# A change to a kernel

A Trainium2 kernel in raw Bass for eight cores. Each change is traced through the code before it is run; then its result is given, and at the end why.

## The inputs

From the reference program:

~~~python
D_MODEL = 1024
BATCH = 32
SEQ = 2048
DEPTH = 1
POOL_WIDTH = D_MODEL // 2
POOL_WINDOWS = (2, 4, 8, 16)
POOL_GROUP = POOL_WIDTH // len(POOL_WINDOWS)
N_HEADS = 8
HEAD_DIM = 64
N_KV_GROUPS = 2
HEADS_PER_GROUP = N_HEADS // N_KV_GROUPS
ATTN_WIDTH = N_HEADS * HEAD_DIM
KV_WIDTH = N_KV_GROUPS * HEAD_DIM
CMP_BLOCK = 32
CMP_STRIDE = 16
CMP_HIDDEN = 256
SEL_BLOCK = 64
N_SELECT = 8
WINDOW = 512
Q_CHUNK = 64
N_BRANCH = 3
IN_WIDTH = POOL_WIDTH + ATTN_WIDTH + 6 * KV_WIDTH + N_BRANCH * N_HEADS + 2 * D_MODEL
N_GROUPS = 4
EXPERTS_PER_GROUP = 8
N_EXPERTS = N_GROUPS * EXPERTS_PER_GROUP
TOP_K_IN_GROUP = 2
EXPERT_FF = 512
EPS = 1e-6
NEG = -1e30
FORCE_SCORE = 1e4
kernel_name = 'hybrid_pool_nsa_hmoe_block'
def setup_inputs(seed: int = 0) -> dict:
    key = jax.random.key(seed)
    ks = jax.random.split(key, 26)
    L, D, f32 = DEPTH, D_MODEL, jnp.float32
    nrm = lambda k, shape: jax.random.normal(k, shape, f32)
    lin = lambda k, shape, fan: nrm(k, shape) * fan ** -0.5
    return {
        'x': nrm(ks[0], (BATCH, SEQ, D)),
        'c': nrm(ks[1], (BATCH, D)),
        'ada_w': 0.5 * lin(ks[2], (L, D, 6 * D), D),
        'ada_b': 0.02 * nrm(ks[3], (L, 6 * D)),
        'norm1_g': 1.0 + 0.02 * nrm(ks[4], (L, D)),
        'w_in': lin(ks[5], (L, D, IN_WIDTH), D),
        'pool_w': lin(ks[6], (L, len(POOL_WINDOWS), POOL_GROUP, POOL_GROUP), POOL_GROUP),
        'pool_scale': 1.0 + 0.1 * nrm(ks[7], (L, POOL_WIDTH)),
        'cmp_pos': 0.02 * nrm(ks[8], (L, 2, CMP_BLOCK, HEAD_DIM)),
        'cmp_w1': lin(ks[9], (L, 2, CMP_BLOCK * HEAD_DIM, CMP_HIDDEN), CMP_BLOCK * HEAD_DIM),
        'cmp_b1': 0.02 * nrm(ks[10], (L, 2, CMP_HIDDEN)),
        'cmp_w2': lin(ks[11], (L, 2, CMP_HIDDEN, HEAD_DIM), CMP_HIDDEN),
        'w_up_pool': lin(ks[12], (L, POOL_WIDTH, D), POOL_WIDTH),
        'w_up_attn': lin(ks[13], (L, ATTN_WIDTH, D), ATTN_WIDTH),
        'w_out': lin(ks[14], (L, D, D), D),
        'norm2_g': 1.0 + 0.02 * nrm(ks[15], (L, D)),
        'router_g_w': lin(ks[16], (L, D, N_GROUPS), D),
        'router_g_b': 0.01 * nrm(ks[17], (L, N_GROUPS)),
        'router_e_w': lin(ks[18], (L, D, N_EXPERTS), D),
        'router_e_b': 0.01 * nrm(ks[19], (L, N_EXPERTS)),
        'exp_w_gate': lin(ks[20], (L, N_EXPERTS, D, EXPERT_FF), D),
        'exp_w_up': lin(ks[21], (L, N_EXPERTS, D, EXPERT_FF), D),
        'exp_w_down': lin(ks[22], (L, N_EXPERTS, EXPERT_FF, D), EXPERT_FF),
        'final_g': 1.0 + 0.02 * nrm(ks[23], (D,)),
    }
~~~

## The kernel

This version passes the check below. Parts that the changes do not touch are left out, as marked.

~~~python
import numpy as np
from contextlib import ExitStack
import concourse.bass as bass
import concourse.mybir as mybir
from concourse.bass_utils import run_bass_kernel_spmd
F32 = mybir.dt.float32
BF16 = mybir.dt.bfloat16
U8 = mybir.dt.uint8
I32 = mybir.dt.int32
U32 = mybir.dt.uint32
AF = mybir.ActivationFunctionType
ALU = mybir.AluOpType
AX = mybir.AxisListType
D = 1024
S = 2048
NCORES = 8
# ... lines 17 to 23 left out
class Prog:
# ... lines 25 to 49 left out
    def emit(self, eng, fn, reads=(), writes=(), sem=None):
        if self.plan:
            return
        is_dma = sem is not None
        if not is_dma:
            sem = 'c_' + eng
            inc = 1
        else:
            self.sem(sem)
            inc = 16
        waits = {}
        def need(dep, raw):
            s, v, e, d = dep
            if (not d) and e == eng and eng == 'pe':
                return
            if d and is_dma and (not raw) and s == sem:
                return
            if self.known[eng].get(s, 0) >= v:
                return
            waits[s] = max(waits.get(s, 0), v)
        for r in reads:
            k = self._key(r)
            if k in self.lastw:
                need(self.lastw[k], True)
        for w in writes:
            k = self._key(w)
            if k in self.lastw:
                need(self.lastw[k], False)
            for dep in self.readers.get(k, {}).values():
                need(dep, False)
        for s, v in waits.items():
            self.known[eng][s] = v
        self.semcount[sem] += inc
        tick = self.semcount[sem]
        me = (sem, tick, eng, is_dma)
        self.ops[eng].append((list(waits.items()), fn, sem, inc))
        for r in reads:
            k = self._key(r)
            self.readers.setdefault(k, {})[(eng, sem)] = me
        for w in writes:
            k = self._key(w)
            self.lastw[k] = me
            self.readers[k] = {}
# ... lines 93 to 95 left out
        for eng in self.ENGS:
# ... lines 97 to 105 left out
    def fence(self, eng, keys):
# ... lines 107 to 109 left out
        for k in keys:
# ... lines 111 to 114 left out
            for s, v, e, d in deps:
                if self.known[eng].get(s, 0) < v:
                    waits[s] = max(waits.get(s, 0), v)
# ... lines 118 to 121 left out
    def run(self):
        nc = self.nc
        P = self
# ... lines 125 to 147 left out
class Ring:
    def __init__(self, P, slots):
        self.P = P
# ... lines 151 to 157 left out
    def get(self, loader):
        i = self.idx
        self.idx += 1
        if self.P.plan:
            self.seq.append(loader)
            return i, self.slots[i % NR]
        self.top_up()
        assert self.loaded > i, ("ring too many live chunks", i)
        return i, self.slots[i % NR]
    def done(self, i):
        if self.P.plan:
            return
        self.dead.add(i)
        self.top_up()
# ... lines 172 to 182 left out
def build(nseq):
    nc = bass.Bass("TRN2", target_bir_lowering=False)
    ntok = nseq * S
    def din(name, shape, dt=F32):
        return nc.dram_tensor(name, list(shape), dt, kind="ExternalInput").ap()
    x_d = din("x", [ntok, D])
    cT_d = din("cT", [128, 8, nseq])
    adaw_d = din("ada_wc", [24, 128, 2048])
    adabT_d = din("adabT", [128, 48])
    adabr_d = din("adab_r", [nseq, 4 * D])
    n2gr_d = din("n2g_r", [nseq, D])
    n1g_d = din("n1g", [128, 8])
    fgbc_d = din("fg_bc", [128, D])
    wch_d = din("wch", [NCH, 128, SLOT])
    poolw_d = din("pool_w_r", [128, 4, 128])
    psc_d = din("pscT", [128, 4])
    posT_d = din("posT", [128, 2, 16])
# ... lines 200 to 205 stand in the diff
    maskD_d = din("maskD", [128, 128])
    maskW_d = din("maskW", [128, 128])
    maskC_d = din("maskC", [128, 16, 128])
    e40_d = din("e40", [64, 2560])
    ptcur_d = din("ptcur", [128, 4, 128])
    ptfirst_d = din("ptfirst", [128, 4, 128])
    ptprev_d = din("ptprev", [128, 4, 128])
    ovl_d = din("ovl1", [128, 33])
    selv_d = din("selvalid", [128, 16, 32])
    selb_d = din("selbias", [128, 16, 32])
    tri_d = din("tri", [128, 128])
    tri32_d = din("tri32", [128, 32, 32])
    ebase_d = din("ebase", [128, 32])
    codes_d = din("codes", [128, 2, ntok // 128])
    thr_d = din("thr", [128, ntok // 128])
    brow_d = din("brow", [128, 2])
    wfirst_d = din("wfirst", [128, 12])
    y_d = nc.dram_tensor("y", [ntok, D], F32, kind="ExternalOutput").ap()
    NT = ntok // 128
    NB = 2 * NT + NEXP - 1
    NS = -(-NB // NL)
    NBR = NL * NS
    assert NBR <= 256
    ROWS = NEXP * NT + 256
    WB = 128 * 24576
    x1_d = nc.dram_tensor("x1s", [ntok, D], F32).ap()
    h2_d = nc.dram_tensor("h2s", [ntok, D], BF16).ap()
    yk_d = nc.dram_tensor("yks", [2 * ntok, D], F32).ap()
    wsc_d = nc.dram_tensor("wsc", [NEXP * WB], U8).ap()
# ... lines 235 to 240 stand in the diff
        def sb(name, shape, dt, stack=es):
            uniq[0] += 1
            return stack.enter_context(nc.sbuf_tensor(f"{name}_u{uniq[0]}", list(shape), dt))
        identb = sb("identb", [128, 128], BF16)
        identf = sb("identf_s", [128, 128], F32)
        wk = sb("wk", [128, NT, 2], F32)
# ... lines 247 to 249 left out
        codes = sb("codes_s", [128, 2, nseq * 16], F32)
        slotu = [sb(f'slotu{i}', [128, 8], U32) for i in range(2)]
        thr = sb("thr", [128, nseq * 16], F32)
        banks = [es.enter_context(nc.psum_tensor(f"bank{i}", [128, 512], F32)) for i in range(6)]
        ACCA = es.enter_context(nc.psum_tensor("ACCA", [128, 512], F32))
        ACCB = es.enter_context(nc.psum_tensor("ACCB", [128, 512], F32))
        R = Ring(P, [])
# ... lines 257 to 259 left out
        def PS():
            b = banks[P.nbank % 6]
# ... lines 262 to 264 left out
        def PSY():
            pools['y'] += 1
            return banks[4 + pools['y'] % 2]
        def PSA():
            pools['a'] += 1
            return banks[pools['a'] % 3]
        def PSD():
            pools['d'] += 1
            return banks[3 + pools['d'] % 3]
        def MM(out, lhsT, rhs, start=True, stop=True, rd=(), wr=()):
            P.emit('pe', lambda e: e.matmul(out, lhsT, rhs, start=start, stop=stop, skip_group_check=True), rd, wr)
        def TR(out, in_, ident, rd=(), wr=()):
            P.emit('pe', lambda e: e.transpose(out, in_, ident), rd, wr)
        def ACT(out, in_, func, rd=(), wr=(), **kw):
            P.emit('act', lambda e: e.activation(out=out, in_=in_, func=func, **kw), rd, wr)
        def ACOPY(out, in_, rd=(), wr=()):
            P.emit('act', lambda e: e.copy(out=out, in_=in_), rd, wr)
# ... lines 282 to 286 left out
        def TT(out, in0, in1, op, rd=(), wr=(), eng='dve'):
            P.emit(eng, lambda e: e.tensor_tensor(out=out, in0=in0, in1=in1, op=op), rd, wr)
        def STT(out, in0, scalar, in1, op0, op1, rd=(), wr=()):
            P.emit('dve', lambda e: e.scalar_tensor_tensor(out=out, in0=in0, scalar=scalar, in1=in1, op0=op0, op1=op1), rd, wr)
        def CP(out, in_, rd=(), wr=(), eng='dve'):
            P.emit(eng, lambda e: e.tensor_copy(out=out, in_=in_), rd, wr)
        def DMA(eng, out, in_, sem, rd=(), wr=()):
            P.emit(eng, lambda e: e.dma_start(out=out, in_=in_), rd, wr, sem=sem)
        def plainchunk(src, n):
            def loader(slot, si):
                DMA('pool', slot[:, 0:n], src[:, 0:n], f'ring{si}', (), [slot])
            return loader
        def wstream(c):
            n = 1120 if c in (2, 11) else 1536 if c >= 15 else 2048
            def loader(slot, si):
                if c not in stored:
                    stored.add(c)
                    DMA('pool', slot[:, 0:n], wch_d[c][:, 0:n], f'ring{si}', (), [slot])
                    DMA('sp', wst_d[c][:, 0:n], slot[:, 0:n], f'wst{si}', [slot], [('wst', c)])
                else:
                    DMA('sp', slot[:, 0:n], wst_d[c][:, 0:n], f'ringh{si}', [('wst', c)], [slot])
            return loader
        def V3(ap2d, a):
            return ap2d.rearrange("p (a b) -> p a b", a=a)
        def phase_a(ph):
            def a(name, shape, dt):
                return sb(name, shape, dt, ph)
# ... lines 314 to 318 left out
            ptprev = a("ptprev_s", [128, 4, 128], BF16)
            selvalid = a("selvalid_s", [128, 16, 32], BF16)
            selbiasc = a("selbias_s", [128, 16, 32], BF16)
            modT = a("modT", [128, 16, nseq], F32)
            s1T = a("s1T", [128, 8, nseq], F32)
            poolw = a("poolw_s", [128, 4, 128], BF16)
# ... lines 325 to 332 stand in the diff
            wfirst = a("wfirst_s", [128, 12], F32)
            g1bc = a("g1bc", [128, D], F32)
            s2bc = a("s2bc", [128, D], F32)
            sh2bc = a("sh2bc", [128, D], F32)
            ksr = [a(f"ksr{g}", [128, 2560], BF16) for g in range(2)]
            kwr = [a(f"kwr{g}", [128, 1536], BF16) for g in range(2)]
# ... lines 339 to 351 left out
            mixT = a("mixT", [128, 8, 512], BF16)
# ... lines 353 to 362 left out
            tmp4 = a('tmp4', [128, 2, 4, 32], F32)
            psc = a('psc', [128, 2, 32], F32)
            score = a('score', [128, 2, 32], F32)
            m8 = a('m8', [128, 2, 8], F32)
            selb = a('selb', [128, 2, 64], BF16)
            den = a('den', [128, 3, 2, 4], F32)
            coef = a('coef', [128, 3, 2, 4], F32)
            oattn = [a('oattn', [128, 512], BF16)] * 2
# ... lines 371 to 377 stand in the diff
            mhalf = a("mhalf", [128, 1], F32)
            rv2 = a("rv2", [128, 4], F32)
            ss2 = a("ss2", [128, 4], F32)
            lgs = [a(f'lg{i}', [128, 4, 36], F32) for i in range(2)]
            sm = a('sm', [128, 8, 4], F32)
            goh = a('goh', [128, 4, 4], F32)
            eg = a('eg', [128, 4, 4], F32)
            lesel = a('lesel', [128, 4, 8], F32)
            t8 = a('t8', [128, 4, 8], F32)
            o8 = a('o8', [128, 2, 4, 8], F32)
# ... lines 388 to 400 stand in the diff
            mrow = [h2t[0:nseq, :], s2bc[0:nseq, :]]
            brw = [x2[i][0:nseq, :] for i in range(2)]
            n2row = g1bc[0:nseq, :]
            def MS(ap, v, t):
                P.emit('dve', lambda e: e.memset(ap, v), (), [t])
# ... lines 406 to 413 left out
                MS(t[:], 1.0, t)
            DMA('pool', cT[:], cT_d, 'l_cT', (), [cT])
            DMA('pool', identb[:], identf_d, 'l_idb', (), [identb])
            for c in range(NR):
                R.warm(c)
# ... lines 419 to 425 stand in the diff
            late = [(posT, posT_d), (ptcur, ptcur_d), (ptfirst, ptfirst_d), (ptprev, ptprev_d), (poolw, poolw_d), (w2sb, w2r_d),
                    (maskD, maskD_d), (maskW, maskW_d), (selvalid, selv_d), (selbiasc, selb_d), (tri, tri_d)]
            for n_, (dst, src) in enumerate(late):
                DMA('pool', dst[:], src, f'lt{n_}', (), [dst])
            for p in range(2):
                for g in range(2):
                    DMA('pool', vcaug[p][:, g, 64:97], ovl_d, f'lo{p}{g}', (), [vcaug[p]])
            for m in range(5):
                o_ = m * 512
                DMA('pool', ksr[0][64:128, o_:o_ + 512], e40_d[:, o_:o_ + 512], f'le0{m}', (), [('ks', 0, m)])
                DMA('pool', ksr[1][0:64, o_:o_ + 512], e40_d[:, o_:o_ + 512], f'le1{m}', (), [('ks', 1, m)])
            def adac(j):
                return plainchunk(adaw_d[j], 2048)
            for j in range(8):
                ci, w = R.get(adac(j))
                wv = V3(w[:, 0:2048], 8)
                bk = PS()
                for fc in range(2):
                    for k in range(8):
                        MM(bk[:, fc * nseq:(fc + 1) * nseq], wv[:, k, fc * 128:(fc + 1) * 128], cT[:, k, :],
                           start=(k == 0), stop=(k == 7), rd=[w, cT], wr=[bk])
                R.done(ci)
                TT(modT[:, 2 * j:2 * j + 2, :], V3(bk[:, 0:2 * nseq], 2),
                   adabT[:, 2 * j:2 * j + 2].unsqueeze(2).broadcast_to([128, 2, nseq]), ALU.add, rd=[bk, adabT], wr=[modT])
# ... lines 450 to 455 stand in the diff
                P.emit('dve', lambda e: e.tensor_copy(out=base[1][:, 4, :], in_=ebase[:]), [ebase], [base[1]])
                MS(fill[:], PAD, fill)
# ... lines 458 to 463 stand in the diff
                    for q in range(4):
                        ci, w = R.get(adac(8 + q4 * 4 + q))
                        wv = V3(w[:, 0:2048], 8)
                        for k in range(8):
                            MM(bk[0:nseq, 0:256], cT[:, k, :], wv[:, k, :], start=(k == 0), stop=(k == 7), rd=[w, cT], wr=[bk])
                        R.done(ci)
                        cs = slice(q * 256, q * 256 + 256)
                        TT(mr[:, cs], bk[0:nseq, 0:256], br[:, cs], ALU.add, rd=[bk, br], wr=[mr])
                        yield 1.0
                    if q4 == 0:
                        TS(mr, mr, 0.5, None, ALU.mult, rd=[mr], wr=[mr])
# ... lines 475 to 481 stand in the diff
                for q in range(2):
                    casts.append((wsc3[e_][:, q * 12288:(q + 1) * 12288].bitcast(BF16), eall_d[e_][:, q * 6144:(q + 1) * 6144]))
            ncast = [0]
            def cast_some(n):
                for _ in range(n):
                    if ncast[0] < len(casts):
                        dst, src = casts[ncast[0]]
                        DMA('pool', dst, src, f'cast{ncast[0] % 6}', (), [('wsc', ncast[0])])
                        ncast[0] += 1
            def WC(c):
                return R.get(wstream(c))
            def mmcost(n):
                return max(n, 64) * 0.00043
            def d1_load(si, i):
                r0 = si * 512 + i * 128
                DMA('sp', xs[i % 2][:], x_d[r0:r0 + 128, :], f'xl{i % 2}', (), [xs[i % 2]])
            def gap(x):
                return ('gap', x)
# ... lines 500 to 508 left out
            def d1n3(si, pr):
                for j in range(2):
                    i = 2 * pr + j
                    TS(xn[j][:], xs[j][:], rv[:, i:i + 1], None, ALU.mult, rd=[xs[j], (rv.name, i)], wr=[xn[j]])
                    if pr == 0:
                        d1_load(si, i + 2)
            def d1(si, pre):
                b, st = divmod(si, 4)
                p = si % 2
# ... lines 518 to 522 left out
                for pr in range(2):
# ... lines 524 to 532 left out
                    for h in range(2):
# ... lines 534 to 538 left out
                        for c in range(4):
                            cc = 4 * h + c
                            o_, i_ = h1T[:, cc, pr * 256:(pr + 1) * 256], tv[h][:, c * 256:(c + 1) * 256]
# ... lines 542 to 579 left out
                for hp in range(2):
                    ca, w = WC(3 + hp)
                    wv = V3(w[:, 0:2048], 8)
# ... lines 583 to 593 left out
                for hp in range(2):
                    ca, w = WC(5 + hp)
                    wv = V3(w[:, 0:2048], 8)
                    for h2 in range(2):
# ... lines 598 to 601 left out
                        if hp == 0:
                            for g in range(2):
                                s_ = V3(bk[64 * g:64 * g + 64, :], 32)
                                ACOPY(KG[h2][0:64, 1:33, g, :], s_, rd=[bk], wr=[KG[h2]])
                                CP(KG[h2][64:128, 0:32, g, :], s_, rd=[bk], wr=[KG[h2]])
                        else:
                            kr, nm, m = (ksr, 'ks', 5) if h2 == 0 else (kwr, 'kw', 3)
                            o_ = (si % m) * 512
# ... lines 610 to 613 left out
                for g in range(4):
                    bk = PSY()
                    gs = slice(g * 128, (g + 1) * 128)
# ... lines 617 to 649 left out
                for kv in range(2):
# ... lines 651 to 655 left out
                    for qd in range(2):
                        ca, w = WC(7 + 2 * kv + qd)
                        wv = V3(w[:, 0:2048], 8)
# ... lines 659 to 681 left out
                    X, Y = xg_[:, :, :, 0:nb], tg_[:, :, :, 0:nb]
# ... lines 683 to 706 left out
            def att(si, ms):
# ... lines 708 to 794 left out
                for i in range(4):
# ... lines 796 to 822 left out
                    def S_(t):
                        br, g, kj, first, last = tasks[t]
# ... lines 825 to 827 left out
                        if br == 'win':
                            o_ = (sj % 3) * 512 + (kj % 4) * 128
                            MM(V3(bk[:, :], 4), kwr[g][:, o_:o_ + 128], rq_(g, i), rd=[('kw', g, sj % 3), (qz[g].name, i)], wr=[bk])
                        else:
                            o_ = (sj % 5) * 512 + (kj % 4) * 128
                            MM(V3(bk[:, :], 4), ksr[g][:, o_:o_ + 128], rq_(g, i), rd=[('ks', g, sj % 5), (qz[g].name, i)], wr=[bk])
                    def E_(t):
                        br, g, kj, first, last = tasks[t]
# ... lines 836 to 842 left out
                    def V_(t):
                        br, g, kj, first, last = tasks[t]
# ... lines 845 to 850 left out
                        for hh in range(4):
                            MM(accb[:, hh * 65:(hh + 1) * 65], pt[:, hh * 128:(hh + 1) * 128], va,
                               start=(first and hh == 0), stop=last, rd=[pt, key], wr=[accb])
                        if last:
                            dst = owin if br == 'win' else osel
                            ACOPY(dst[:, g].rearrange("p a b -> p (a b)"), accb[:, 0:260], rd=[accb], wr=[dst])
# ... lines 857 to 880 left out
            def d2_pre(si):
                for i in range(2):
                    r0 = si * 512 + i * 128
                    DMA('sp', x2[i % 2][:], x_d[r0:r0 + 128, :], f'x2l{i % 2}', (), [x2[i % 2]])
            def gates(si, nxt):
                b, st = divmod(si, 4)
                p = si % 2
                h1T = h1Ts[p]
                hk = [(h1T.name, 0), (h1T.name, 1)]
# ... lines 890 to 895 stand in the diff
                ns = 0
                for side in range(2):
                    srcT = ypl[p] if side == 0 else oaT[p]
                    sk_ = [(srcT.name, g) for g in range(4)] if side == 0 else [srcT]
                    for dc in range(8):
                        cm, wm = WC(15 + side * 8 + dc)
                        bkg = PSD()
                        for k in range(8):
                            MM(bkg[:, :], wm[:, k * 128:(k + 1) * 128], h1T[:, k, :], start=(k == 0), stop=(k == 7), rd=[wm] + hk, wr=[bkg])
                            yield mmcost(512)
                        sg_ = sigh[:, ns % 2, :]
                        sk = ('sig', ns % 2)
# ... lines 908 to 912 left out
                        for kc in range(4):
                            MM(bka[:, :], wm[:, 1024 + kc * 128:1152 + kc * 128], srcT[:, kc, :], start=(kc == 0), stop=(kc == 3),
                               rd=[wm] + sk_, wr=[bka])
                            yield mmcost(512)
                        if side == 0:
                            STT(mixT[:, dc, :], sg_, 1.0, bka[:, :], ALU.add, ALU.mult, rd=[sk, bka], wr=[mixT])
                        else:
                            STT(sg_, sg_, 1.0, bka[:, :], ALU.add, ALU.mult, rd=[sk, bka], wr=[sk])
                            TT(mixT[:, dc, :], sg_, mixT[:, dc, :], ALU.add, rd=[sk, mixT], wr=[mixT])
                        R.done(cm)
                    if side == 0:
                        d2_pre(si)
            def outpost(si, last):
# ... lines 926 to 946 stand in the diff
                    hb = hbs[i % 2]
                    ACT(hb[:], t[:], AF.Square, rd=[t], wr=[hb, (ss2.name, i)], accum_out=ss2[:, i:i + 1])
                    yield gap(1.0)
                    TS(rv2[:, i:i + 1], ss2[:, i:i + 1], 1.0 / D, EPS, ALU.mult, ALU.add, rd=[(ss2.name, i)], wr=[(rv2.name, i)])
                    TT(rv2[:, i:i + 1], rv2[:, i:i + 1], mhalf[:], ALU.pow, rd=[(rv2.name, i), mhalf], wr=[(rv2.name, i)], eng='pool')
                    yield gap(1.0)
# ... lines 953 to 985 stand in the diff
                def red(out, in_, op, rd, wr):
                    P.emit('dve', lambda e: e.tensor_reduce(out=out, in_=in_, axis=AX.X, op=op), rd, wr)
                def b3(ap2, n):
                    return ap2.unsqueeze(2).broadcast_to([128, 4, n])
                def wf(a0, n):
                    return wfirst[:, a0:a0 + n].unsqueeze(1).broadcast_to([128, 4, n])
                L4 = lg[:, :, 0:4]
                gmax, gsum, gp_, mm, m0, m1, ed, w0 = [sm[:, q, :] for q in range(8)]
                red(gmax, L4, ALU.max, [lg], [sm])
                TT(eg[:], L4, b3(gmax, 4), ALU.subtract, rd=[lg, sm], wr=[eg])
                TT(goh[:], L4, b3(gmax, 4), ALU.is_equal, rd=[lg, sm], wr=[goh])
                ACT(eg[:], eg[:], AF.Exp, rd=[eg], wr=[eg])
                yield 1
                TT(goh[:], goh[:], wf(8, 4), ALU.mult, rd=[goh, wfirst], wr=[goh])
                red(mm, goh[:], ALU.max, [goh], [sm])
                TT(goh[:], goh[:], b3(mm, 4), ALU.is_equal, rd=[goh, sm], wr=[goh])
                yield 1
                red(gsum, eg[:], ALU.add, [eg], [sm])
                P.emit('dve', lambda e: e.reciprocal(out=gp_, in_=gsum), [sm], [sm])
                TT(lesel[:], lg[:, :, 4:12], b3(goh[:, :, 0], 8), ALU.mult, rd=[lg, goh], wr=[lesel])
                yield 1
                for g in range(1, 4):
                    TT(t8[:], lg[:, :, 4 + 8 * g:12 + 8 * g], b3(goh[:, :, g], 8), ALU.mult, rd=[lg, goh], wr=[t8])
                    TT(lesel[:], lesel[:], t8[:], ALU.add, rd=[lesel, t8], wr=[lesel])
                    yield 1
                for k, mk in enumerate([m0, m1]):
                    red(mk, lesel[:], ALU.max, [lesel], [sm])
                    TT(t8[:], lesel[:], b3(mk, 8), ALU.is_equal, rd=[lesel, sm], wr=[t8])
                    TT(t8[:], t8[:], wf(0, 8), ALU.mult, rd=[t8, wfirst], wr=[t8])
                    yield 1
                    red(mm, t8[:], ALU.max, [t8], [sm])
                    TT(o8[:, k], t8[:], b3(mm, 8), ALU.is_equal, rd=[t8, sm], wr=[o8])
                    if k == 0:
                        STT(lesel[:], o8[:, 0], -1e30, lesel[:], ALU.mult, ALU.add, rd=[o8, lesel], wr=[lesel])
                    yield 1
                TT(ed, m1, m0, ALU.subtract, rd=[sm], wr=[sm])
# ... lines 1022 to 1024 left out
                P.emit('dve', lambda e: e.reciprocal(out=w0, in_=w0), [sm], [sm])
                TT(w0, w0, gp_, ALU.mult, rd=[sm], wr=[sm])
                yield 1
                j0 = gst * 4
                CP(wk[:, j0:j0 + 4, 0], w0, rd=[sm], wr=[wk])
                TT(wk[:, j0:j0 + 4, 1], ed, w0, ALU.mult, rd=[sm], wr=[wk])
                yield 1
                for k in range(2):
                    TT(OH[:, k].rearrange("p t (g e) -> p t g e", g=4), goh[:].unsqueeze(3).broadcast_to([128, 4, 4, 8]),
                       o8[:, k].unsqueeze(2).broadcast_to([128, 4, 4, 8]), ALU.mult, rd=[goh, o8], wr=[OH])
                TT(Ab[:], OH[:, 0], OH[:, 1], ALU.add, rd=[OH], wr=[Ab])
# ... lines 1036 to 1038 left out
                MM(bk[:, 0:128], tri[:], Ab[:].rearrange("p t e -> p (t e)"), rd=[tri, Ab], wr=[bk])
                MM(bk[:, 128:256], onesb[:], Ab[:].rearrange("p t e -> p (t e)"), rd=[onesb, Ab], wr=[bk])
                bs, bp = base[gst % 2], base[(gst + 1) % 2]
                CP(bs[:, 0, :], bp[:, 4, :], rd=[bp], wr=[bs])
                for t in range(4):
                    TT(bs[:, t + 1, :], bs[:, t, :], bk[:, 128 + 32 * t:160 + 32 * t], ALU.add, rd=[bs, bk], wr=[bs])
# ... lines 1045 to 1052 stand in the diff
                yield 1
                yield 1
                idflat = idt_d.rearrange("r (c o) -> (r c) o", o=1)
                for k in range(2):
                    for i in range(4):
                        P.emit('pool', lambda e, k=k, i=i: e.indirect_dma_start(
                            out=idflat, out_offset=bass.IndirectOffsetOnAxis(ap=su[:, k * 4 + i:k * 4 + i + 1], axis=0),
                            in_=codes[:, k, j0 + i:j0 + i + 1], in_offset=None),
                            [su, codes] + ([('idt', 'fill', f) for f in range(ROWS // 128)] if gst == 0 else []),
                            [('idt', gst, k, i)], sem=f'sc{gst % 2}')
# ... lines 1063 to 1065 left out
            def par(key, gs):
                tot = [totals.get((key, n)) for n in range(len(gs))]
                if None in tot:
                    for n, g in enumerate(gs):
# ... lines 1070 to 1075 left out
                acc_ = [0.0] * len(gs)
                live = [True] * len(gs)
                while any(live):
                    fr = [acc_[n] / max(tot[n], 1e-9) if live[n] else 2.0 for n in range(len(gs))]
                    n = fr.index(min(fr))
                    try:
                        c = next(gs[n])
# ... lines 1083 to 1087 left out
            def chain(gs):
# ... lines 1089 to 1125 left out
        def phase_b(ph):
# ... lines 1127 to 1145 left out
            NXG = 6
            xg = [sb(f"xg{i}", [128, D], BF16, ph) for i in range(NXG)]
            xT = [sb(f"xT{i}", [128, 8, 128], BF16, ph) for i in range(2)]
# ... lines 1149 to 1154 left out
            def red(out, in_, op, rd, wr):
                P.emit('dve', lambda e: e.tensor_reduce(out=out, in_=in_, axis=AX.X, op=op), rd, wr)
            last = base[(4 * nseq - 1) % 2]
# ... lines 1158 to 1208 left out
            def wload(n, after=()):
                l, s_ = order[n]
                b_ = l * NS + s_
# ... lines 1212 to 1217 left out
                P.emit('sp', go, [eoff] + list(after), [wl[l]], sem=f'wl{l}')
            def gather(n):
                l, s_ = order[n]
                b_ = l * NS + s_
                t = xg[n % NXG]
                P.emit('pool', lambda e: e.indirect_dma_start(
                    out=t[:], out_offset=None, in_=h2_d,
                    in_offset=bass.IndirectOffsetOnAxis(ap=gidu[:, b_:b_ + 1], axis=0),
                    bounds_check=bound(e, ntok - 1), oob_is_err=False), [gidu], [t], sem=f'xg{n % NXG}')
            def stage_t(n):
                t, x_ = xg[n % NXG], xT[n % 2]
# ... lines 1229 to 1233 left out
            def stage_gu(n):
                l, s_ = order[n]
                w, x_ = wl[l], xT[n % 2]
# ... lines 1237 to 1248 left out
            def stage_d(n):
                l, s_ = order[n]
                b_ = l * NS + s_
# ... lines 1252 to 1272 left out
            for n in range(NBR):
# ... lines 1274 to 1278 left out
                if n > 0:
                    stage_d(n - 1)
                    l, s_ = order[n - 1]
# ... lines 1282 to 1285 left out
            def cb(t, q):
                j = t % NCB
                o_ = (j % 2) * 6144 + q * 2048
# ... lines 1289 to 1304 left out
            def cloady(t):
                r0 = t * 128
                for k in range(2):
                    DMA('sp', cb(t, 1 + k), yk_d[k * ntok + r0:k * ntok + r0 + 128, :], f'cy{k}_{t % NCB}', YK, [(f'c{k}', t % NCB)])
            def cmain(t):
                i = t % NCB
                b = t // 16
                x_, y0, y1 = cb(t, 0), cb(t, 1), cb(t, 2)
# ... lines 1313 to 1315 left out
            def cmid(t):
                i = t % NCB
                x_, y0 = cb(t, 0), cb(t, 1)
# ... lines 1319 to 1322 left out
            def cfin(t):
                i = t % NCB
                x_ = cb(t, 0)
# ... lines 1326 to 1351 left out
        P.plan = True
        gen()
        R.seq = []
        gen()
        P.plan = False
# ... lines 1357 to 1359 left out
def _consts():
# ... lines 1361 to 1409 left out
    t32 = (np.arange(32)[:, None] > np.arange(32)[None, :]).astype(f)
# ... lines 1411 to 1420 left out
def _chunks(wp, inp):
# ... lines 1422 to 1431 left out
    w1 = np.asarray(inp['cmp_w1'][0], f)
    for kv in range(2):
        t = np.transpose(w1[kv].reshape(2, 16, 64, 256), (0, 2, 1, 3)).reshape(128, 16, 256)
        for qd in range(2):
            put(7 + 2 * kv + qd, t[:, 8 * qd:8 * qd + 8].reshape(128, 2048))
    for side in range(2):
        up = np.asarray(inp['w_up_pool' if side == 0 else 'w_up_attn'][0], f)
# ... lines 1439 to 1441 left out
    wo = np.asarray(inp['w_out'][0], f)
    for dh in range(2):
        for kh in range(2):
            put(31 + dh * 2 + kh, _rows(wo[kh * 512:(kh + 1) * 512, dh * 512:(dh + 1) * 512], 4))
    return ch
def prep_shared(inp):
    f = np.float32
    m = dict(_consts())
    m['ada_wc'] = _cols(np.asarray(inp['ada_w'][0], f), 24)
    adab = np.asarray(inp['ada_b'][0], f)
    m['adabT'] = _fm(adab, 48)
    m['n1g'] = _fm(inp['norm1_g'][0], 8)
    m['fg_bc'] = np.ascontiguousarray(np.broadcast_to(np.asarray(inp['final_g'], f)[None], (128, D)), f)
    w_in = np.asarray(inp['w_in'][0], f)
    qperm = np.array([512 + (g * 4 + hh) * 64 + d for hh in range(4) for g in range(2) for d in range(64)])
# ... lines 1457 to 1462 stand in the diff
    pos = np.asarray(inp['cmp_pos'][0], f)
    m['posT'] = np.ascontiguousarray(np.transpose(pos.reshape(2, 2, 16, 64), (1, 3, 0, 2)).reshape(128, 2, 16))
    b1 = np.asarray(inp['cmp_b1'][0], f)
    m['b1T'] = np.ascontiguousarray(np.transpose(b1.reshape(2, 2, 128), (2, 0, 1)))
    w2 = np.asarray(inp['cmp_w2'][0], f)
    m['w2r'] = np.ascontiguousarray(np.transpose(w2.reshape(2, 2, 128, 64), (2, 0, 1, 3)))
    rwf = np.concatenate([np.asarray(inp['router_g_w'][0], f), np.asarray(inp['router_e_w'][0], f)], 1)
    m['rw'] = np.ascontiguousarray(np.transpose(rwf.reshape(8, 128, 36), (1, 0, 2)))
    rb = np.concatenate([np.asarray(inp['router_g_b'][0], f), np.asarray(inp['router_e_b'][0], f)], 0)
    m['rb_bc'] = np.ascontiguousarray(np.broadcast_to(rb[None], (128, 36)), f)
    ea = np.zeros((NEXP, 128, 12288), f)
    ea[:, :, 0:4096] = np.transpose(np.asarray(inp['exp_w_gate'][0], f).reshape(NEXP, 8, 128, 512), (0, 2, 1, 3)).reshape(NEXP, 128, 4096)
    ea[:, :, 4096:8192] = np.transpose(np.asarray(inp['exp_w_up'][0], f).reshape(NEXP, 8, 128, 512), (0, 2, 1, 3)).reshape(NEXP, 128, 4096)
    ea[:, :, 8192:12288] = np.transpose(np.asarray(inp['exp_w_down'][0], f).reshape(NEXP, 4, 128, 1024), (0, 2, 1, 3)).reshape(NEXP, 128, 4096)
    m['exp_all'] = ea
    return m
def prep_core(inp, shared, b0, nseq):
# ... lines 1480 to 1485 stand in the diff
    ntok = nseq * S
    m['adab_r'] = np.ascontiguousarray(np.broadcast_to(np.asarray(inp['ada_b'][0][2048:6144], f)[None], (nseq, 4 * D)))
    m['n2g_r'] = np.ascontiguousarray(np.broadcast_to(np.asarray(inp['norm2_g'][0], f)[None], (nseq, D)))
    m['ebase'] = np.ascontiguousarray(np.broadcast_to(np.arange(NEXP) * ntok, (128, NEXP)), f)
    tok = (np.arange(ntok // 128)[None, :] * 128 + np.arange(128)[:, None])
    m['thr'] = np.ascontiguousarray(np.broadcast_to(np.arange(ntok // 128) * 128 + 0.5, (128, ntok // 128)), f)
    m['codes'] = np.ascontiguousarray(np.stack([tok, tok + ntok], 1), f)
    return m
_NC_CACHE = {}
def kernel(**inputs):
    nseq = 32 // NCORES
    if nseq not in _NC_CACHE:
        _NC_CACHE[nseq] = build(nseq)
    nc = _NC_CACHE[nseq]
    shared = prep_shared(inputs)
    in_maps = [prep_core(inputs, shared, core * nseq, nseq) for core in range(NCORES)]
    res = run_bass_kernel_spmd(nc, in_maps, core_ids=list(range(NCORES)))
    out = np.concatenate([np.asarray(r["y"], np.float32).reshape(nseq, S, D) for r in res.results], axis=0)
    return out
~~~

## The check

Each version is built for the chip and then run in the instruction-level simulator with its race detector on. The run must end, and the outputs must be finite and agree with the reference within bounds. A version can fail by a data race, a semaphore race, a deadlock, NaN or inf, wrong values, a read of memory that it has not written, or a refusal by the build. The simulator fills memory that was never written with NaN and refuses most reads of bytes that still belong to an earlier tile.

## Change 1, to the kernel above

~~~diff
--- before.py
+++ after.py
@@ -200,6 +200,8 @@
     b1T_d = din("b1T", [128, 2, 2])
     w2r_d = din("w2r", [128, 2, 2, 64])
     rw_d = din("rw", [128, 8, 36])
+    xT_d = din("xT", [ntok // 128, 128, 1024])
+    wot_d = din("wo_t", [8, 128, 1024])
     rbbc_d = din("rb_bc", [128, 36])
     eall_d = din("exp_all", [NEXP, 128, 12288])
     identf_d = din("identf", [128, 128])
@@ -235,6 +237,9 @@
     idt_d = nc.dram_tensor("idt", [ROWS, 128], F32).ap()
     wst_d = nc.dram_tensor("wst", [NCH, 128, SLOT], BF16).ap()
     mod_d = nc.dram_tensor("mods", [nseq, 4 * D], F32).ap()
+    G_d = nc.dram_tensor("gs", [nseq, 128, 288], F32).ap()
+    W2_d = nc.dram_tensor("w2s", [nseq, 128, 8, 108], BF16).ap()
+    cc_d = nc.dram_tensor("ccs", [nseq, 36], F32).ap()
     with ExitStack() as es:
         P = Prog(nc, es)
         uniq = [0]
@@ -325,8 +330,9 @@
             pscT = a("pscT_s", [128, 4], F32)
             biasc = a("biasc", [128, 2, 2], F32)
             w2sb = a("w2sb", [128, 2, 2, 64], BF16)
-            rw = a("rw_s", [128, 8, 36], F32)
-            rb_bc = a("rb_bc_s", [128, 36], F32)
+            G = a("G", [128, 8, 36], F32)
+            W2 = a("W2", [128, 8, 108], BF16)
+            cbc = a("cbc", [128, 36], F32)
             cT = a("cT_s", [128, 8, nseq], BF16)
             tri = a("tri_s", [128, 128], BF16)
             onesb = a("onesb", [128, 128], BF16)
@@ -371,7 +377,7 @@
             hbs = [a(f"hb{i}", [128, D], BF16) for i in range(2)]
             wores = [a(f"wores{i}", [128, 2048], BF16) for i in range(4)]
             sigh = a('sigh', [128, 2, 512], F32)
-            h2f = sigh[:].rearrange("p a b -> p (a b)").rearrange("p (a b) -> p a b", a=8)
+            xT = sigh[:].rearrange("p a b -> p (a b)").rearrange("p (a b) -> p a b", a=8)
             tmp = a('tmp', [128, 512], F32)
             x2 = [a(f"x2{i}", [128, D], F32) for i in range(2)]
             h2t = a("h2t", [128, D], F32)
@@ -388,13 +394,12 @@
             OH = a('OH', [128, 2, 4, 32], F32)
             Ab = a('Ab', [128, 4, 32], BF16)
             rk = a('rk', [128, 4, 32], F32)
-            t32 = a('t32', [128, 4, 32], F32)
             slotf = a('slotf', [128, 2, 4], F32)
             NSUP = 4 * nseq
             ring = [a(f"ring{i}", [128, SLOT], BF16) for i in range(NR)]
             R.slots = ring
-            adabT = a("adabT_s", [128, 48], F32)
-            n1g = a("n1g_s", [128, 8], F32)
+            adabT = tmp[:, 208:256]
+            n1g = tmp[:, 200:208]
             posT = a("posT_s", [128, 2, 16], BF16)
             b1T = a("b1T_s", [128, 2, 2], F32)
             fill = tmp[:, 0:128]
@@ -419,7 +424,7 @@
             for q in range(2):
                 DMA('sp', xs[q][:], x_d[q * 128:q * 128 + 128, :], f'xl{q}', (), [xs[q]])
             for (dst, src) in [(adabT, adabT_d), (n1g, n1g_d), (b1T, b1T_d), (n2row, n2gr_d), (identf, identf_d), (pscT, psc_d),
-                               (rw, rw_d), (rb_bc, rbbc_d), (codes, codes_d), (thr, thr_d), (wfirst, wfirst_d),
+                               (codes, codes_d), (thr, thr_d), (wfirst, wfirst_d),
                                (ebase, ebase_d), (brow, brow_d)]:
                 DMA('sp', dst[:], src, 'cst_sp', (), [dst])
             P.barrier(skip=[f'ring{i}' for i in range(NR)] + ['xl0', 'xl1'])
@@ -450,6 +455,10 @@
             TS(s1T[:], modT[:, 8:16, :], 1.0, None, ALU.add, rd=[modT], wr=[s1T])
             TT(s1T[:], s1T[:], n1g[:].unsqueeze(2).broadcast_to([128, 8, nseq]), ALU.mult, rd=[s1T, n1g], wr=[s1T])
             TS(w2sb[:], w2sb[:], 0.5, None, ALU.mult, rd=[w2sb], wr=[w2sb])
+            def wotc(kc):
+                def loader(slot, si):
+                    DMA('sp', slot[:, :].bitcast(F32), wot_d[kc], f'ringh{si}', (), [slot])
+                return loader
             def modgen():
                 for q in range(4):
                     DMA('pool', wores[q][:], wch_d[31 + q][:, 0:2048], f'lw{q}', (), [wores[q]])
@@ -458,6 +467,18 @@
                 for f in range(ROWS // 128):
                     DMA('sp', idt_d[f * 128:(f + 1) * 128, :], fill[:], 'fill', [fill], [('idt', 'fill', f)])
                 bk = banks[3]
+                hf = hbs[0][:].bitcast(F32)
+                rwt = V3(hf[:, 0:288], 8)
+                rbt = hf[:, 288:324]
+                mT = hf[:, 324:324 + 24 * nseq].rearrange("p (q c s) -> p q c s", q=3, c=8)
+                mf = mixT[:].rearrange("p a b -> p (a b)").bitcast(F32)
+                N2 = 36 * nseq
+                GG = mf[:, 0:8 * N2].rearrange("p (c s e) -> p c s e", c=8, s=nseq)
+                w2f = mf[:, 8 * N2:9 * N2].rearrange("p (s e) -> p s e", s=nseq)
+                g_t = hbs[1][:, 0:576].bitcast(F32)
+                w2t = hbs[1][:, 0:108 * nseq].rearrange("p (s j e) -> p s j e", s=nseq, j=3)
+                DMA('sp', rwt, rw_d, 'l_rw', (), [hbs[0]])
+                DMA('sp', rbt, rbbc_d, 'l_rb', (), [hbs[0]])
                 for q4 in range(4):
                     mr, br = mrow[q4 % 2], brw[q4 % 2]
                     DMA('sp', br, adabr_d[:, q4 * D:(q4 + 1) * D], f'brwl{q4 % 2}', (), [br])
@@ -475,7 +496,36 @@
                     if q4 == 2:
                         TS(mr, mr, 1.0, None, ALU.add, rd=[mr], wr=[mr])
                         TT(mr, mr, n2row, ALU.mult, rd=[mr, n2row], wr=[mr])
+                    if q4 < 3:
+                        for c in range(8):
+                            TR(bk[:, c * nseq:(c + 1) * nseq], mr[:, c * 128:(c + 1) * 128], identf[0:nseq, 0:nseq], rd=[mr], wr=[bk])
+                        CP(mT[:, q4], V3(bk[:, 0:8 * nseq], 8), rd=[bk], wr=[hbs[0]])
                     DMA('sp', mod_d[:, q4 * D:(q4 + 1) * D], mr, f'modst{q4 % 2}', [mr], [('mod_d', q4)])
+                for c in range(8):
+                    MM(bk[0:nseq, 0:36], mT[:, 1, c, :], rwt[:, c, :], start=(c == 0), stop=(c == 7), rd=[hbs[0]], wr=[bk])
+                TT(tmp[0:nseq, 128:164], bk[0:nseq, 0:36], rbt[0:nseq, :], ALU.add, rd=[bk, hbs[0]], wr=['ctmp'])
+                DMA('sp', cc_d, tmp[0:nseq, 128:164], 'ccst', ['ctmp'], ['cc_d'])
+                yield 0.5
+                for s_ in range(nseq):
+                    TT(V3(g_t, 8), rwt, mT[:, 2, :, s_:s_ + 1].broadcast_to([128, 8, 36]), ALU.mult, rd=[hbs[0]], wr=[hbs[1]])
+                    DMA('sp', G_d[s_], g_t, 'gst', [hbs[1]], [('G_d', s_)])
+                    TT(GG[:, :, s_, :], V3(g_t, 8), mT[:, 0, :, s_:s_ + 1].broadcast_to([128, 8, 36]), ALU.mult, rd=[hbs[0], hbs[1]], wr=[mixT])
+                    yield 0.5
+                for kc in range(8):
+                    ci, w = R.get(wotc(kc))
+                    wv = V3(w[:, :].bitcast(F32), 8)
+                    for c in range(8):
+                        MM(bk[:, 0:N2], wv[:, c, :], GG[:, c].rearrange("p s e -> p (s e)"), start=(c == 0), stop=(c == 7), rd=[w, mixT], wr=[bk])
+                        yield 0.5
+                    R.done(ci)
+                    p3 = V3(bk[:, 0:N2], nseq)
+                    CP(w2t[:, :, 0, :], p3, rd=[bk], wr=[hbs[1]])
+                    TT(w2f, p3, w2t[:, :, 0, :], ALU.subtract, rd=[bk, hbs[1]], wr=[mixT])
+                    CP(w2t[:, :, 1, :], w2f, rd=[mixT], wr=[hbs[1]])
+                    TT(w2f, w2f, w2t[:, :, 1, :], ALU.subtract, rd=[mixT, hbs[1]], wr=[mixT])
+                    CP(w2t[:, :, 2, :], w2f, rd=[mixT], wr=[hbs[1]])
+                    DMA('sp', W2_d[:, :, kc, :].rearrange("s p e -> p s e"), w2t.rearrange("p s j e -> p s (j e)"), 'w2st', [hbs[1]], [('W2_d', kc)])
+                    yield 0.5
             MODK = [('mod_d', q) for q in range(4)]
             casts = []
             for e_ in range(NEXP):
@@ -890,6 +940,9 @@
                 if st == 0:
                     for (dst, i4, nm) in [(g1bc, 0, 'g1l'), (sh2bc, 1, 'sh2l'), (s2bc, 2, 's2l')]:
                         DMA('sp', dst[:], mod_d[b:b + 1, i4 * D:(i4 + 1) * D].broadcast_to([128, D]), nm, MODK, [dst])
+                    DMA('sp', G[:].rearrange("p a b -> p (a b)"), G_d[b], 'Gl', [('G_d', b)], [G])
+                    DMA('sp', W2[:], W2_d[b], 'W2l', [('W2_d', q) for q in range(8)], [W2])
+                    DMA('sp', cbc[:], cc_d[b:b + 1, :].broadcast_to([128, 36]), 'cbl', ['cc_d'], [cbc])
                 if nxt is not None:
                     for q in range(2):
                         d1_load(nxt, q)
@@ -926,21 +979,45 @@
                 p = si % 2
                 lg = lgs[p]
                 xb = banks[3]
+                uc = [0]
+                def unit():
+                    u = uc[0]
+                    uc[0] += 1
+                    if last:
+                        b_ = banks[4 + u % 2]
+                        return b_[:, 0:256], [b_], [b_]
+                    h = u % 2
+                    return xb[:, h * 256:(h + 1) * 256], [('xb', h)] + ([xb] if u < 2 else []), [('xb', h), xb]
+                def xload(i):
+                    DMA('sp', xT.rearrange("p a b -> p (a b)"), xT_d[si * 4 + i], 'xTl', (), [('sig', 0), ('sig', 1)])
                 def oX(i):
                     t = x2[i % 2]
                     r0 = (si * 4 + i) * 128
-                    for dh in range(2):
-                        ob = banks[4 + dh] if last else xb
+                    for u in range(4):
+                        ob, wk_, rk_ = unit()
                         for k in range(8):
-                            w = wores[dh * 2 + k // 4]
-                            MM(ob[:, :], mixT[:, k, i * 128:(i + 1) * 128], w[:, (k % 4) * 512:(k % 4 + 1) * 512], start=(k == 0), stop=(k == 7),
-                               rd=[mixT, w], wr=[ob])
-                            yield mmcost(512)
-                        TT(tmp[:], ob[:, :], g1bc[:, dh * 512:(dh + 1) * 512], ALU.mult, rd=[ob, g1bc], wr=[tmp])
-                        x_ = t[:, dh * 512:(dh + 1) * 512]
-                        TT(x_, x_, tmp[:], ALU.add, rd=[tmp, t], wr=[t])
-                        yield gap(1.2)
+                            w = wores[(u // 2) * 2 + k // 4]
+                            o_ = (k % 4) * 512 + (u % 2) * 256
+                            MM(ob, mixT[:, k, i * 128:(i + 1) * 128], w[:, o_:o_ + 256], start=(k == 0), stop=(k == 7),
+                               rd=[mixT, w], wr=wk_)
+                            yield mmcost(256)
+                        cs = slice(u * 256, (u + 1) * 256)
+                        tm = tmp[:, (u % 2) * 256:(u % 2 + 1) * 256]
+                        TT(tm, ob, g1bc[:, cs], ALU.mult, rd=rk_ + [g1bc], wr=[tmp])
+                        TT(t[:, cs], t[:, cs], tm, ALU.add, rd=[tmp, t], wr=[t])
+                        yield gap(0.2)
+                    ob, wk_, rk_ = unit()
+                    for c in range(8):
+                        MM(ob[:, 0:36], xT[:, c, :], G[:, c, :], start=(c == 0), stop=(c == 7), rd=[('sig', c // 4), G], wr=wk_)
+                        yield 0.25
+                    for k in range(8):
+                        MM(ob[:, 36:144], mixT[:, k, i * 128:(i + 1) * 128], W2[:, k, :], start=(k == 0), stop=(k == 7), rd=[mixT, W2], wr=wk_)
+                        yield 0.1
+                    P.emit('dve', lambda e: e.tensor_reduce(out=lg[:, i, :], in_=ob[:, 0:144].rearrange("p (a e) -> p e a", a=4), axis=AX.X, op=ALU.add),
+                           rk_, [lg])
                     DMA('sp', x1_d[r0:r0 + 128, :], t[:], f'x1s{i % 2}', [t], [('x1', i % 2)])
+                    if i + 1 < 4:
+                        xload(i + 1)
                 def oN(i):
                     t = x2[i % 2]
                     r0 = (si * 4 + i) * 128
@@ -953,33 +1030,15 @@
                     STT(h2t[:], t[:], rv2[:, i:i + 1], s2bc[:], ALU.mult, ALU.mult, rd=[t, (rv2.name, i), s2bc], wr=[h2t])
                     if i + 2 < 4:
                         DMA('sp', t[:], x_d[r0 + 256:r0 + 384, :], f'x2l{i % 2}', (), [t])
-                    TT(h2t[:], h2t[:], sh2bc[:], ALU.add, rd=[h2t, sh2bc], wr=[h2t], eng='dve' if last else 'pool')
-                    yield gap(1.0)
-                def oT(i):
-                    r0 = (si * 4 + i) * 128
-                    hb = hbs[i % 2]
-                    for h in range(2):
-                        for c in range(4):
-                            TR(xb[:, c * 128:(c + 1) * 128], h2t[:, (4 * h + c) * 128:(4 * h + c + 1) * 128], identf[:], rd=[h2t], wr=[xb])
-                            yield 0.25
-                        fo = h2f[:, 4 * h:4 * h + 4, :].rearrange("p a b -> p (a b)")
-                        CP(fo, xb[:, :], rd=[xb], wr=[('sig', h)])
-                        if h == 0:
-                            ACOPY(hb[:], h2t[:], rd=[h2t], wr=[hb])
-                            DMA('sp', h2_d[r0:r0 + 128, :], hb[:], f'h2s{i % 2}', [hb], [('h2', i % 2)])
-                        yield gap(1.5)
-                    for c in range(8):
-                        MM(xb[:, 0:36], h2f[:, c, :], rw[:, c, :], start=(c == 0), stop=(c == 7), rd=[('sig', c // 4), rw], wr=[xb])
-                        yield 0.4
-                    TT(lg[:, i, :], xb[:, 0:36], rb_bc[:], ALU.add, rd=[xb, rb_bc], wr=[lg])
-                    yield gap(0.6)
+                    STT(lg[:, i, :], lg[:, i, :], rv2[:, i:i + 1], cbc[:], ALU.mult, ALU.add, rd=[lg, (rv2.name, i), cbc], wr=[lg])
+                    TT(hb[:], h2t[:], sh2bc[:], ALU.add, rd=[h2t, sh2bc], wr=[hb], eng='dve' if last else 'pool')
+                    DMA('sp', h2_d[r0:r0 + 128, :], hb[:], f'h2s{i % 2}', [hb], [('h2', i % 2)])
+                    yield gap(0.5)
+                xload(0)
                 yield gap(2.0)
-                yield from oX(0)
                 for i in range(4):
+                    yield from oX(i)
                     yield from oN(i)
-                    if i + 1 < 4:
-                        yield from oX(i + 1)
-                    yield from oT(i)
             def misc(si):
                 gst = si
                 lg = lgs[si % 2]
@@ -1045,8 +1104,8 @@
                 TT(rk[:], V3(bk[:, 0:128], 4), bs[:, 0:4, :], ALU.add, rd=[bk, bs], wr=[rk])
                 yield 1
                 for k in range(2):
-                    TT(t32[:], OH[:, k], rk[:], ALU.mult, rd=[OH, rk], wr=[t32])
-                    red(slotf[:, k, :], t32[:], ALU.add, [t32], [slotf])
+                    TT(tmp4[:, 0], OH[:, k], rk[:], ALU.mult, rd=[OH, rk], wr=[tmp4])
+                    red(slotf[:, k, :], tmp4[:, 0], ALU.add, [tmp4], [slotf])
                 su = slotu[gst % 2]
                 CP(su[:], slotf[:].rearrange("p k t -> p (k t)"), rd=[slotf], wr=[su])
                 yield 1
@@ -1457,6 +1516,8 @@
     cols = np.concatenate([np.arange(0, 512), np.arange(1408, 1536), np.arange(1664, 1792), np.arange(1792, 1816),
                            qperm, np.arange(1024, 1152), np.arange(1152, 1280), np.arange(1280, 1408),
                            np.arange(1536, 1664), np.arange(1816, 3864)])
+    wo = np.asarray(inp['w_out'][0], f)
+    m['wo_t'] = np.ascontiguousarray(np.transpose(wo.reshape(8, 128, 8, 128), (0, 3, 2, 1)).reshape(8, 128, 1024))
     m['wch'] = _chunks(w_in[:, cols], inp)
     m['pool_w_r'] = np.ascontiguousarray(np.transpose(np.asarray(inp['pool_w'][0], f), (1, 0, 2)))
     m['pscT'] = _fm(inp['pool_scale'][0], 4)
@@ -1480,6 +1541,7 @@
     f = np.float32
     m = dict(shared)
     m['x'] = np.ascontiguousarray(np.asarray(inp['x'][b0:b0 + nseq], f).reshape(nseq * S, D))
+    m['xT'] = np.ascontiguousarray(np.transpose(m['x'].reshape(-1, 128, 8, 128), (0, 3, 2, 1)).reshape(-1, 128, 1024))
     c = np.asarray(inp['c'][b0:b0 + nseq], f)
     ck = np.transpose(c.reshape(nseq, 8, 128), (2, 1, 0))
     m['cT'] = np.ascontiguousarray(ck)
~~~

### Trace

1. Hunks in order.
- New inputs `xT_d`, `wot_d`; DRAM scratch `G_d`, `W2_d`, `cc_d`.
- `rw`, `rb_bc` replaced by `G`, `W2`, `cbc`; `h2f` renamed `xT` (view of `sigh`); `t32` removed.
- `adabT`, `n1g` become views `tmp[:, 208:256]`, `tmp[:, 200:208]`; `rw`, `rb_bc` loads dropped.
- `wotc`: fp32 load into a ring slot, semaphore `ringh{si}`.
- `modgen`: views of `hbs[0]`, `hbs[1]`, `mixT`; transposes and matmuls in `banks[3]`; stores on `ccst`, `gst`, `w2st`.
- `gates`: loads on `Gl`, `W2l`, `cbl`.
- `outpost`: `unit()` halves of `xb` or `banks[4]`/`banks[5]`; `xload`; logits in `oX`; `oN` writes `hb`; `oT` removed.
- `misc`: `tmp4[:, 0]` for `t32`.
- Host: `wo_t`, `xT`.

2. Sizes: nseq = 4, N2 = 144. `hf` has 512 floats; `mT` ends at 324 + 96 = 420. `GG` plus `w2f` end at 1296 of 2048. `g_t` is 288 floats; `w2t` 432 bf16. `wores` loads `wch_d[..][:, 0:2048]`, so SLOT is at least 2048; `wotc` needs exactly 2048, and the constant is left out. SBUF: added 1152 + 1728 + 144, removed 1152 + 144 + 512 + 192 + 32, net +992 bytes; the total cannot be formed.

3. Do `adabT` and `n1g` collide inside `tmp`? `fill` is 0:128, `ctmp` 128:164, `n1g` 200:208, `adabT` 208:256: disjoint. Both are loaded before `P.barrier`. The first overwrite is `tm` in `oX`, on the same engine, after `TT(modT...)` and `TT(s1T...)`. That `tm` write waits on `rk_`, a matmul which needs `mixT`, built from `h1T`, far downstream of those reads. The `cc_d` store reads `tmp[0:4, 128:164]` under `'ctmp'`, while `tm` is written under `tmp`. The chain: `cbl` load reads `'cc_d'`, so sp waits for `ccst`; `xload(0)` comes later on sp, but the u = 0 write does not wait on it. The DVE does pass through `modgen`: `wr=[hbs[1]]` for s_ = 1 waits on `gst`, another semaphore. Remaining link: `d2_pre` is issued on sp after `cbl`, and `TT(t[:, cs], ...)` waits `x2l`, but only after `tm` is written. Other link: the weights of `gates`. `wstream` uses pool on first load, sp afterwards; with `nxt`, `d1_load` follows on sp. Where `d1(nxt)` and `outpost(0)` sit is left out. Also `W2` matmuls come later than u = 0. No printed DVE wait is on `ccst` itself, so a race is not ruled out here.

4. Transposes in `modgen`. `TR(bk[:, c*4:(c+1)*4], mr[:, ...], identf[0:4, 0:4])`: fp32 in, 128×4 out, after DVE reads of `bk` by key. `mr` is written and read through the same AP objects. `CP(mT[:, q4], ..., wr=[hbs[0]])` at q4 = 0 waits on `lastw`, which is `l_rb`. Was `l_rw` waited on? The `l_rb` DMA writes the same key on another semaphore, so sp waits `l_rw` ≥ 16 before issuing it. Order is carried through.

5. `g_t` loop. s_ = 0: write `hbs[1]`, store (`gst` 16), `GG` read. s_ = 1: the write waits `gst` ≥ 16 and the DVE reader; s_ = 3 ends at 64. Each `gst` store follows the previous one's completion, so counts are unambiguous. `w2t` at kc = 0 waits `gst` ≥ 64. `w2st` runs 16..128 likewise, each `CP` to `hbs[1]` waiting for the last store. `W2l` waits 128. The `w2f` write under `mixT` waits for the matmuls reading `GG`, and kc + 1 matmuls wait for it: over-ordered, harmless.

6. `ringh{si}` is shared with reloads of the same slot; the slot's readers gate each load, one in flight per slot. A `wst` store reading the slot is a keyed reader too. Closed by `wr [slot]`.

7. Algebra. logits = rv2·(x1·s2)@rw + sh2@rw + rb, x1 = x + (mix@Wo)·g1. `G` = rw·s2 (q = 2), `GG` = G·g1 (q = 0), cc uses q = 1, matching `gates`. `wo_t[kc][p, c, j]` = wo[kc·128+j, c·128+p], contraction over the output column: W2[k row] = Σ Wo·GG. `wores` is bf16 while `wo_t` is fp32, a small logit difference only. `xT[tile][p, c, tok]` = x[tok, c·128+p]. Three bf16 terms plus the x term make a = 4 in the reduce. In one unit the second group's `start=True` clears written-bits, not data; columns 0:36 are complete by then. Values hold.

8. `unit()` with `last` false, tile i = 0. u = 0: matmuls write `xb[:, 0:256]`, keys `('xb',0)`, `xb`. DVE `TT(tm, ob, ...)` reads, keys `('xb',0)`, `xb`. u = 1: writes 256:512 with `('xb',1)` and `xb`, so it waits for that DVE read. DVE then reads 256:512 under `('xb',1)`, `xb`. u = 2: `wk_` is `[('xb',0)]` only, since `[xb] if u < 2`. Its waits: last writer on pe (skipped), reader of `('xb',0)`, the u = 0 read, already known. `rd=[mixT, w]` adds nothing about the u = 1 read. So the eight matmuls into `banks[3]` columns 0:256 are unordered with the DVE read of columns 256:512 of the same bank, all 128 partitions. Could an interleaved stream close it? A PE wait on a later DVE tick from another generator of `par` might land in the `gap(0.2)`, but this would have to happen for u = 2..19 in each non-last super-tile; no printed line arranges it, and the halves exist to let the overlap happen. The Trainium skill, "PSUM — Partial Sum Buffer", states that a TensorE write and a VectorE read in one bank × quadrant collide even at disjoint columns, and that guarding must go by bank, not address. This is a bank conflict. The bits are no further issue: one group is open at a time.

9. `last` true: units alternate `banks[4]`, `banks[5]` with whole-bank keys; properly ordered.

10. `xload`. Writes `('sig',0)`, `('sig',1)` after the readers in `gates` or the previous tile's matmuls; one load in flight on `xTl`. fp32 × fp32 and bf16 × bf16 operand pairs match. Ordered by key.

11. `oN`. `lg[:, i]` is written by the reduce before the `STT`. `hb` gets Square output, then the `TT`, then the store; the next Square waits `h2s`. GpSimd reads SBUF only. Removing `oT` drops waits on `xb`, `sig`, `h2t`; `h2t` remains keyed between `STT` and the pool `TT`. The reload of `t` waits on `x1s` as a reader.

12. `tmp4[:, 0]` is [128, 4, 32], keyed `tmp4`, written and reduced with no yield between. Other users of `tmp4` in `att` are left out.

13. Weighing. Step 8 is missing from the emitted waits in super-tile 0 and repeats per unit. Step 3 is only possible and is also a race. A space refusal cannot be judged. The forecast is a data race: the PSUM bank conflict in `banks[3]` between unit 2's matmuls and unit 1's `TT` read.

Verdict before the run: it fails with a data race (chance of passing: 14 in 100).

### Result

The version failed with a data race.

~~~text
PsumBankConflict: PSUM bank conflict (core 0): DVE READ(bank3) and the earlier PE WRITE(bank3) both use PSUM bank 3, partitions 0-31, and nothing orders them: the earlier instruction is PE instruction #1628 and engine DVE is only synchronized with PE instructions through #1616.
Prior Instruction I-2006 :  PE Matmult out=[dt.float32@bank3_set:[[512, 128], [1, 256]]] in=[dt.bfloat16@wores3_u412_set+1536:[[2048, 128], [1, 256]], dt.bfloat16@mixT_u380_set+3584:[[4096, 128], [1, 128]]] start_tensor_calc=False stop_tensor_calc=True tile_size=(128, 128) tile_position=(0, 0)  update:S[c_pe]++1
Current Instruction I-47379 : DVE TensorTensor out=[dt.float32@tmp_u414_set+256:[[512, 128], [1, 256]]] in=[dt.float32@bank3_set+256:[[512, 128], [1, 256]], dt.float32@g1bc_u348_set+256:[[1024, 128], [1, 256]]] op=AluOpType.mult  update:S[c_dve]++1
~~~

## Trying a fix

Step 8 found it. `wores3` at +1536 and `mixT` at +3584 are `i` = 0, `u` = 2, `k` = 7, PE instruction #1628; the DVE read at +256 is `u` = 1. Every unit must write under `xb`. Step 3's `'ctmp'` store also lacks its owner's key `tmp`, so it gets it.

~~~diff
--- before.py
+++ after.py
@@ -505,5 +505,5 @@
                     MM(bk[0:nseq, 0:36], mT[:, 1, c, :], rwt[:, c, :], start=(c == 0), stop=(c == 7), rd=[hbs[0]], wr=[bk])
                 TT(tmp[0:nseq, 128:164], bk[0:nseq, 0:36], rbt[0:nseq, :], ALU.add, rd=[bk, hbs[0]], wr=['ctmp'])
-                DMA('sp', cc_d, tmp[0:nseq, 128:164], 'ccst', ['ctmp'], ['cc_d'])
+                DMA('sp', cc_d, tmp[0:nseq, 128:164], 'ccst', ['ctmp', tmp], ['cc_d'])
                 yield 0.5
                 for s_ in range(nseq):
@@ -988,5 +988,5 @@
                         return b_[:, 0:256], [b_], [b_]
                     h = u % 2
-                    return xb[:, h * 256:(h + 1) * 256], [('xb', h)] + ([xb] if u < 2 else []), [('xb', h), xb]
+                    return xb[:, h * 256:(h + 1) * 256], [xb], [xb]
                 def xload(i):
                     DMA('sp', xT.rearrange("p a b -> p (a b)"), xT_d[si * 4 + i], 'xTl', (), [('sig', 0), ('sig', 1)])
~~~

Each unit's matmuls now wait for the previous unit's DVE read of bank 3, and each read waits for that unit's last matmul, so the two engines alternate on the bank. The first write of `tmp` in `oX` also waits for `ccst`. Neither wait can close a cycle, since both follow emission order. No space is added. The risk left is a later fault that the stopped run never reached, such as `tmp4` in `misc` or the router's values. Chance of passing: 80 in 100.

The patched version passed the check.

The run confirms that whole-bank keys clear the conflict; the patched version was not run on a chip. The patch cures the fault and gives up the overlap of one half's matmuls with the other half's read. "Every unit must write under `xb`" holds only with `last` false: otherwise `b_` is the key. Dropping `if u < 2` would also do. No run tested the `'ctmp'` line alone, so its need is not proven.

## Why change 1 failed

The rule comes from the message and from the Trainium skill, "PSUM — Partial Sum Buffer", and they agree: a TensorE write and a VectorE read in one bank × quadrant collide even on disjoint columns. A chip would be harmed whenever the two overlap in time: status 1004 and mostly wrong reads (not run). Before the change, `wr=[ob]` and `rd=[ob, g1bc]` keyed the whole bank.

The trace in hindsight. The forecast was right, and step 8 decided it. Settled: the build accepted the kernel, closing the space doubt of step 2, and no interleaved wait closed the gap of step 8. Step 3's possible second fault, `'ctmp'` against `tmp`, rested on left-out scheduling lines. The patched version adds `tmp` to the store's reads, so its pass does not tell whether an unprinted or indirect order already covered that pair. Steps 2 (SLOT) and 12 also rested on left-out lines.

To carry over. When a change double-buffers inside one PSUM bank by column halves over the same partitions, check that each matmul waits for the last VectorE or ScalarE access to the whole bank, not only to its own half, and that each such access waits for the last matmul issued before it into that bank. Run the key logic past the first two units, where a conditional key drops out.
